# Issuing the second head's decay segment inside the w_out granule, with the matching ScalarE reordering, in the SSD scan

A Trainium2 kernel in raw Bass, reviewed for correctness before it was run.

## The reference

~~~python
import math
import jax, jax.numpy as jnp
from jax import lax
import numpy as np
D_MODEL = 2048
BATCH = 1
SEQ = 256
DEPTH = 1
DEC_BATCH = 8
DEC_SEQ = 8
PAST_LEN = 2048
PAGE_SIZE = 128
D_MIX = 2 * D_MODEL
D_SSM = D_MIX // 2
D_CONV = D_MIX - D_SSM
SSD_HEAD_DIM = 64
SSD_HEADS = D_SSM // SSD_HEAD_DIM
SSD_GROUPS = 4
SSD_REP = SSD_HEADS // SSD_GROUPS
SSD_STATE = 128
SSD_CONV_W = 4
SSD_CHUNK = 128
D_XBC = D_SSM + 2 * SSD_GROUPS * SSD_STATE
CONF_CONV_W = 31
D_FF = 4 * D_MODEL
Z_END = D_SSM
XBC_END = Z_END + D_XBC
DT_END = XBC_END + SSD_HEADS
N_IN = DT_END + 2 * D_CONV
EPS = 1e-6
kernel_name = "hymba_ssd_conformer_sandwich_decoder_step"
def rmsnorm(x, w):
    xf = x.astype(jnp.float32)
    r = lax.rsqrt(jnp.mean(xf * xf, axis=-1, keepdims=True) + EPS)
    return (xf * r).astype(x.dtype) * w
def layernorm(x, w, b):
    xf = x.astype(jnp.float32)
    mu = jnp.mean(xf, axis=-1, keepdims=True)
    var = jnp.mean(jnp.square(xf - mu), axis=-1, keepdims=True)
    return ((xf - mu) * lax.rsqrt(var + EPS)).astype(x.dtype) * w + b
def causal_depthwise_conv(u, buf, w, b):
    ext = jnp.concatenate([buf.astype(u.dtype), u], axis=1)
    ch = u.shape[-1]
    out = lax.conv_general_dilated(ext, w[:, None, :].astype(u.dtype), window_strides=(1,), padding='VALID',
                                   dimension_numbers=('NWC', 'WIO', 'NWC'), feature_group_count=ch)
    new_buf = ext[:, -(w.shape[0] - 1):]
    return out + b, new_buf
def ssd_scan(x, dt, A, B, C, h0):
    b, l = x.shape[:2]
    q = min(SSD_CHUNK, l)
    nc = -(-l // q)
    pad = nc * q - l
    if pad:
        padf = lambda a: jnp.pad(a, [(0, 0), (0, pad)] + [(0, 0)] * (a.ndim - 2))
        x, dt, B, C = padf(x), padf(dt), padf(B), padf(C)
    x = x.reshape(b, nc, q, *x.shape[2:])
    dt = dt.reshape(b, nc, q, *dt.shape[2:])
    B = B.reshape(b, nc, q, *B.shape[2:])
    C = C.reshape(b, nc, q, *C.shape[2:])
    cum = jnp.cumsum(dt * A, axis=2)
    causal = jnp.tril(jnp.ones((q, q), dtype=bool))[None, None, :, :, None, None]
    seg = cum[:, :, :, None] - cum[:, :, None, :]
    Lmat = jnp.exp(jnp.where(causal, seg, -jnp.inf))
    CB = jnp.einsum('bcign,bcjgn->bcijg', C, B)
    W = CB[..., None] * Lmat * dt[:, :, None]
    y_diag = jnp.einsum('bcijgr,bcjgrp->bcigrp', W, x)
    decay_to_end = jnp.exp(cum[:, :, -1:] - cum)
    chunk_states = jnp.einsum('bcjgn,bcjgr,bcjgrp->bcgrpn', B, decay_to_end * dt, x)
    chunk_decay = jnp.exp(cum[:, :, -1])
    def step(h, inp):
        d, s = inp
        return d[..., None, None] * h + s, h
    h_final, h_starts = lax.scan(step, h0, (jnp.moveaxis(chunk_decay, 1, 0), jnp.moveaxis(chunk_states, 1, 0)))
    h_starts = jnp.moveaxis(h_starts, 0, 1)
    y_off = jnp.einsum('bcign,bcgrpn->bcigrp', C, h_starts) * jnp.exp(cum)[..., None]
    y = (y_diag + y_off).reshape(b, nc * q, *x.shape[3:])[:, :l]
    return y, h_final
def mixer(u, h0, ssd_buf, conf_buf, w_in, ssd_conv_w, ssd_conv_b, dt_bias, a_log, d_skip, ssd_norm_w,
          conf_conv_w, conf_conv_b, conf_norm_w, conf_norm_b, w_out):
    b, l, _ = u.shape
    dtype = u.dtype
    proj = u @ w_in
    z = proj[..., :Z_END]
    xbc = proj[..., Z_END:XBC_END]
    dt_raw = proj[..., XBC_END:DT_END]
    glu = proj[..., DT_END:]
    xbc_c, new_ssd_buf = causal_depthwise_conv(xbc, ssd_buf, ssd_conv_w, ssd_conv_b)
    xbc_c = jax.nn.silu(xbc_c)
    xs = xbc_c[..., :D_SSM]
    Bm = xbc_c[..., D_SSM:D_SSM + SSD_GROUPS * SSD_STATE]
    Cm = xbc_c[..., D_SSM + SSD_GROUPS * SSD_STATE:]
    dt = jax.nn.softplus(dt_raw.astype(jnp.float32) + dt_bias.astype(jnp.float32))
    A = -jnp.exp(a_log.astype(jnp.float32))
    x5 = xs.astype(jnp.float32).reshape(b, l, SSD_GROUPS, SSD_REP, SSD_HEAD_DIM)
    y, h_new = ssd_scan(x5, dt.reshape(b, l, SSD_GROUPS, SSD_REP), A.reshape(SSD_GROUPS, SSD_REP),
                        Bm.astype(jnp.float32).reshape(b, l, SSD_GROUPS, SSD_STATE),
                        Cm.astype(jnp.float32).reshape(b, l, SSD_GROUPS, SSD_STATE),
                        h0.astype(jnp.float32).reshape(b, SSD_GROUPS, SSD_REP, SSD_HEAD_DIM, SSD_STATE))
    y = y + d_skip.astype(jnp.float32).reshape(SSD_GROUPS, SSD_REP)[..., None] * x5
    g = y.reshape(b, l, D_SSM) * jax.nn.silu(z.astype(jnp.float32))
    g = g.reshape(b, l, SSD_GROUPS, D_SSM // SSD_GROUPS)
    g = g * lax.rsqrt(jnp.mean(g * g, axis=-1, keepdims=True) + EPS)
    ssd_out = g.reshape(b, l, D_SSM).astype(dtype) * ssd_norm_w
    v = glu[..., :D_CONV] * jax.nn.sigmoid(glu[..., D_CONV:])
    vc, new_conf_buf = causal_depthwise_conv(v, conf_buf, conf_conv_w, conf_conv_b)
    conf_out = jax.nn.silu(layernorm(vc, conf_norm_w, conf_norm_b))
    mix = jnp.concatenate([ssd_out, conf_out], axis=-1) @ w_out
    h_new = h_new.reshape(b, SSD_HEADS, SSD_HEAD_DIM, SSD_STATE).astype(dtype)
    return mix, h_new, new_ssd_buf, new_conf_buf
def trunk(x, st_ssm, st_ssd_conv, st_conf, w_in, ssd_conv_w, ssd_conv_b, dt_bias, a_log, d_skip, ssd_norm_w,
          conf_conv_w, conf_conv_b, conf_norm_w, conf_norm_b, w_out, norm_pre_mix, norm_post_mix,
          norm_pre_mlp, norm_post_mlp, w_up, w_down):
    new_ssm, new_sc, new_cc = [], [], []
    for i in range(DEPTH):
        mix, h_new, sbuf, cbuf = mixer(rmsnorm(x, norm_pre_mix[i]), st_ssm[i], st_ssd_conv[i], st_conf[i],
                                       w_in[i], ssd_conv_w[i], ssd_conv_b[i], dt_bias[i], a_log[i], d_skip[i],
                                       ssd_norm_w[i], conf_conv_w[i], conf_conv_b[i], conf_norm_w[i],
                                       conf_norm_b[i], w_out[i])
        x = x + rmsnorm(mix, norm_post_mix[i])
        hid = jnp.square(jax.nn.relu(rmsnorm(x, norm_pre_mlp[i]) @ w_up[i]))
        x = x + rmsnorm(hid @ w_down[i], norm_post_mlp[i])
        new_ssm.append(h_new)
        new_sc.append(sbuf)
        new_cc.append(cbuf)
    return x, jnp.stack(new_ssm), jnp.stack(new_sc), jnp.stack(new_cc)
def setup_inputs(seed: int = 0) -> dict:
    key = jax.random.key(seed)
    ks = jax.random.split(key, 24)
    nrm = lambda k, s, sc: jax.random.normal(k, s, jnp.float32) * sc
    dt0 = jnp.exp(jax.random.uniform(ks[8], (DEPTH, SSD_HEADS), jnp.float32) * (math.log(0.1) - math.log(0.001)) + math.log(0.001))
    dt_bias = dt0 + jnp.log(-jnp.expm1(-dt0))
    a_log = jnp.log(jax.random.uniform(ks[9], (DEPTH, SSD_HEADS), jnp.float32, 1.0, 16.0))
    return {
        "x_prompt": nrm(ks[0], (BATCH, SEQ, D_MODEL), 1.0),
        "x_sample": nrm(ks[1], (DEC_BATCH, DEC_SEQ, D_MODEL), 1.0),
        "state_ssm": nrm(ks[2], (DEPTH, DEC_BATCH, SSD_HEADS, SSD_HEAD_DIM, SSD_STATE), 0.3),
        "state_ssd_conv": nrm(ks[3], (DEPTH, DEC_BATCH, SSD_CONV_W - 1, D_XBC), 1.0),
        "state_conformer_conv": nrm(ks[4], (DEPTH, DEC_BATCH, CONF_CONV_W - 1, D_CONV), 0.5),
        "w_in": nrm(ks[5], (DEPTH, D_MODEL, N_IN), D_MODEL ** -0.5),
        "ssd_conv_w": nrm(ks[6], (DEPTH, SSD_CONV_W, D_XBC), SSD_CONV_W ** -0.5),
        "ssd_conv_b": nrm(ks[7], (DEPTH, D_XBC), 0.02),
        "dt_bias": dt_bias,
        "a_log": a_log,
        "d_skip": 1.0 + nrm(ks[10], (DEPTH, SSD_HEADS), 0.1),
        "ssd_norm_w": 1.0 + nrm(ks[11], (DEPTH, D_SSM), 0.05),
        "conf_conv_w": nrm(ks[12], (DEPTH, CONF_CONV_W, D_CONV), CONF_CONV_W ** -0.5),
        "conf_conv_b": nrm(ks[13], (DEPTH, D_CONV), 0.02),
        "conf_norm_w": 1.0 + nrm(ks[14], (DEPTH, D_CONV), 0.05),
        "conf_norm_b": nrm(ks[15], (DEPTH, D_CONV), 0.02),
        "w_out": nrm(ks[16], (DEPTH, D_MIX, D_MODEL), D_MIX ** -0.5),
        "norm_pre_mix": 1.0 + nrm(ks[17], (DEPTH, D_MODEL), 0.05),
        "norm_post_mix": 1.0 + nrm(ks[18], (DEPTH, D_MODEL), 0.05),
        "norm_pre_mlp": 1.0 + nrm(ks[19], (DEPTH, D_MODEL), 0.05),
        "norm_post_mlp": 1.0 + nrm(ks[20], (DEPTH, D_MODEL), 0.05),
        "w_up": nrm(ks[21], (DEPTH, D_MODEL, D_FF), D_MODEL ** -0.5),
        "w_down": nrm(ks[22], (DEPTH, D_FF, D_MODEL), D_FF ** -0.5),
    }
def reference(x_prompt, x_sample, state_ssm, state_ssd_conv, state_conformer_conv, w_in, ssd_conv_w, ssd_conv_b,
              dt_bias, a_log, d_skip, ssd_norm_w, conf_conv_w, conf_conv_b, conf_norm_w, conf_norm_b, w_out,
              norm_pre_mix, norm_post_mix, norm_pre_mlp, norm_post_mlp, w_up, w_down):
    weights = (w_in, ssd_conv_w, ssd_conv_b, dt_bias, a_log, d_skip, ssd_norm_w, conf_conv_w, conf_conv_b,
               conf_norm_w, conf_norm_b, w_out, norm_pre_mix, norm_post_mix, norm_pre_mlp, norm_post_mlp,
               w_up, w_down)
    dt_p = x_prompt.dtype
    b = x_prompt.shape[0]
    zero_ssm = jnp.zeros((DEPTH, b, SSD_HEADS, SSD_HEAD_DIM, SSD_STATE), dt_p)
    zero_sc = jnp.zeros((DEPTH, b, SSD_CONV_W - 1, D_XBC), dt_p)
    zero_cc = jnp.zeros((DEPTH, b, CONF_CONV_W - 1, D_CONV), dt_p)
    y_prompt, p_ssm, p_sc, p_cc = trunk(x_prompt, zero_ssm, zero_sc, zero_cc, *weights)
    y_sample, s_ssm, s_sc, s_cc = trunk(x_sample, state_ssm, state_ssd_conv, state_conformer_conv, *weights)
    return (y_prompt, y_sample, p_ssm, p_sc, p_cc, s_ssm, s_sc, s_cc)
_drawn_inputs = setup_inputs
def setup_inputs(seed=0):
    import zlib
    import numpy as np
    out = dict(_drawn_inputs(seed))
    spreads = {}
    factors = {'conf_conv_b': 3.335, 'conf_norm_b': 6.93}
    for name, (base, spread) in spreads.items():
        noise = np.random.default_rng([zlib.crc32(name.encode()), seed]).standard_normal(out[name].shape)
        drawn = base * np.exp(spread * noise) if base else spread * noise
        out[name] = __import__('jax').numpy.asarray(drawn.astype(out[name].dtype))
    for name, factor in factors.items():
        out[name] = (out[name] * factor).astype(out[name].dtype)
    return out
~~~

## The kernel before

This version passed the check below.

Parts that the change does not touch are left out, as marked.

~~~python
from contextlib import ExitStack
import numpy as np
import concourse.bass as bass
from concourse import mybir
F32 = mybir.dt.float32
F32R = mybir.dt.float32r
BF16 = mybir.dt.bfloat16
ALU = mybir.AluOpType
ACT = mybir.ActivationFunctionType
ds = bass.ds
P = 128
D = 2048
NT = D // P
SEQ = 256
NB, DS = 8, 8
TOK = SEQ + NB * DS
HEADS, HD, GROUPS, STATE = 32, 64, 4, 128
D_XBC = D + 2 * GROUPS * STATE
NX = D_XBC // P
TAPS, XTAPS = 31, 4
HALO, XHALO = TAPS - 1, XTAPS - 1
D_FF = 4 * D
COL_Z, COL_XBC, COL_DT, COL_GLU = 0, D, D + D_XBC, D + D_XBC + HEADS
EPS = 1e-6
PEXT = HALO + SEQ
SEXT = HALO + DS
VLEN = PEXT + NB * SEXT
XPEXT = XHALO + SEQ
XSEXT = XHALO + DS
XLEN = XPEXT + NB * XSEXT
VNEW = HALO + NB * DS
XNEW = XHALO + NB * XHALO
R_CONV, R_VEC = 0, 31
R_CB, R_NW, R_NB, R_SSD, R_POSTMIX, R_PREMLP, R_DSKIP, R_POSTMLP = range(31, 39)
NROW = 39
Q_DT, Q_GLU, Q_XBC, Q_Z, Q_WC, Q_WS, Q_MLP = 0, 1, 17, 29, 37, 45, 53
Q_END = Q_MLP + 4 * 16
WS_FIRST = ((0, 0), (0, 1), (1, 0), (1, 1), (0, 2), (1, 2), (0, 3), (1, 3))
OUT_BANKS, COL_BANKS = (4, 5, 6, 0, 1, 2, 3), (7, 0, 1)
OUT_BLOCKS = ((0, 0), (0, 1), (1, 0), (1, 1), (0, 2), (2, 0), (2, 1), (3, 0), (3, 1), (2, 2))
# ... lines 41 to 59 left out
def build(nc, x_prompt, x_sample, state_ssm, state_ssd_conv, state_conf, w_in, ssd_conv_w, ssd_conv_b,
# ... lines 61 to 63 left out
    with ExitStack() as ctx:
        def sem(name):
            return ctx.enter_context(nc.semaphore(name))
        slab = ctx.enter_context(nc.sbuf_tensor("slab", [P, 53200], F32, align_bytes=64))
        base = (int(nc.sbuf_base) - 53200 * 4)
        cursor = [0]
        def place(name, shape, dt=F32, at=None):
            size = int(np.prod(shape[1:])) * (2 if dt == BF16 else 4)
            size = -(-size // 32) * 8
# ... lines 73 to 175 left out
        ps = ctx.enter_context(nc.psum_tensor("ps", [P, 8, 512], F32))
# ... lines 177 to 237 left out
        down_k = w_down2.rearrange("(q k p) n -> p q k n", p=P, k=NT)
        def v_prompt(t, n, lo, hi):
            return vx[:, ds(t, n), lo:hi]
        def v_sample(t, n, lo, hi):
            return vx[:, ds(t, n), PEXT:VLEN].rearrange("p n (b j) -> p n b j", b=NB)[:, :, :, lo:hi]
        def v_sample1(t, lo, hi):
            return vx[:, t, PEXT:VLEN].rearrange("p (b j) -> p b j", b=NB)[:, :, lo:hi]
        def seqs(ap):
# ... lines 246 to 254 left out
        def _(sp):
            sp.dma_start(xn[0:NB * DS, 2, :], x_sample.rearrange("b s d -> (b s) d")).then_inc(x_in[2], 16)
            for c in range(2):
                sp.dma_start(xn[:, c, :], x_prompt[0, c * P:(c + 1) * P, :]).then_inc(x_in[c], 16)
            def load(src, pair, kq, width=256):
                if not (isinstance(pair, int) and pair == 0):
                    sp.wait_ge(lo_done[kq], pair)
                sp.dma_start(raw[:, kq, :, 0:width], src).then_inc(raw_ready[kq], 16)
            for s in range(12):
# ... lines 264 to 335 left out
        def _(pool):
# ... lines 337 to 409 left out
            def split(pair0, i, c):
                pair, kq = pair0 + 2 * i + (c + 2) // 4, (c + 2) % 4
                pool.wait_ge(hi_done, 4 * pair + kq + 1)
                pool.tensor_tensor(wlo[:, kq, :, :], raw[:, kq, :, :], whi[:, kq, :, :].bitcast(F32),
                                   ALU.subtract).then_inc(lo_done[kq], 1)
# ... lines 415 to 541 left out
        def _(act):
            def root(out, mean_square):
                act.activation(out, mean_square, ACT.Sqrt, bias=eps[:, 0:1]).then_inc(rooted, 1)
            def expect_root():
                act.activation(eps[0:1, 1:2], eps[0:1, 0:1], ACT.Sqrt)
            def split(pair, kq, width=256):
                act.wait_ge(raw_ready[kq], 16 * (pair + 1))
                if not (isinstance(pair, int) and pair == 0):
                    act.wait_ge(weights_used, 4 * pair + kq - 3)
                act.activation(whi[:, kq, :, 0:width], raw[:, kq, :, 0:width], ACT.Copy).then_inc(hi_done, 1)
            def ahead(pair0, i, c):
# ... lines 553 to 808 left out
            def store_h(T):
# ... lines 810 to 813 left out
                act.dma_start(p_ssm[0, 0].rearrange("(t e) p n -> (e p) t n", e=2)[:, T], pst[:]
                              ).then_inc(pst_out, 16)
            def decay(T, e):
                act.wait_ge(seg_done, 2 * T + e + 1)
                for c in range(3):
                    lo, hi = c * P, min((c + 1) * P, TOK)
                    last = act.activation(wgt[:, e, lo:hi], ps[:, 3, lo:hi], ACT.Relu, scale=-1.0,
                                          bias=tcol[:, c, ds(2 * T + e, 1)])
                last.then_inc(span_done, 1)
# ... lines 823 to 825 left out
                expect_root()
                act.wait_ge(gn_mm, g + 1)
                act.activation(gss[:, g, :], ps[:, 5, 0:TOK], ACT.Sqrt, bias=eps[:, 0:1], scale=float(GROUPS)
                               ).then_inc(rooted, 1)
            def gate_hi(g):
                act.wait_ge(gn_done, g + 1)
                for t in range(4 * g, 4 * g + 4):
                    act.activation(ghi[:, t, :], zg[:, t, :], ACT.Copy, scale=par[:, t, R_SSD:R_SSD + 1]
                                   ).then_inc(ghi_done, 1)
            def wc(i, final=False):
                for j in range(4):
                    T = 4 * i + j
                    first = isinstance(i, int) and i == 0 and j == 0
                    ahead(Q_WC, i, 2 * j)
                    if j == 0:
                        act.wait_ge(bt_trans, i + 1)
                        act.activation(btok[:], ps[:, 4, 0:384].rearrange("p (c n) -> p c n", c=3), ACT.Copy
                                       ).then_inc(btok_ready, 1)
                    if first:
                        conf_silu(3)
                    else:
                        act.wait_ge(y_done, T)
                    decay(T, 0)
                    act.wait_ge(h0_trans, T + 1)
                    act.activation(h0t[:, 0:4, :], ps[:, 6, :].rearrange("p (b n) -> p b n", b=4), ACT.Copy)
                    act.activation(h0t[:, 4:8, :], ps[:, 7, :].rearrange("p (b n) -> p b n", b=4), ACT.Copy
                                   ).then_inc(h0t_ready, 1)
                    if not first:
                        act.wait_ge(hnew_done, T)
                    if not (final and j == 3):
                        load_h0(T + 1, (j + 1) % 2)
                    if j == 0 and i >= 2:
                        gate_hi(i - 2)
                    if j == 1 and i >= 1:
                        gate_root(i - 1)
                    ahead(Q_WC, i, 2 * j + 1)
                    act.wait_ge(ecb_mm, T + 1)
                    if not first:
                        act.wait_ge(y_read, T)
                    act.activation(ecb[:], ps[:, 2, TOK:512], ACT.Copy).then_inc(ecb_ready, 1)
                    act.wait_ge(pstart_done, T + 1)
                    act.activation(hts[:], ps[:, 4, 384:512], ACT.Copy).then_inc(hts_ready, 1)
                    decay(T, 1)
                    if j % 2:
                        p = j // 2
                        act.wait_ge(weights_used, 4 * (Q_WC + 2 * i + p) + 4)
                        act.activation(mix[:, ds(4 * i + 2 * p, 2), :], gemm_bank(0), ACT.Copy
                                       ).then_inc(read_act, 1)
                    if j == 3 and not final:
                        stage_b(i + 1)
                    if not (final and j == 3):
                        stage_x(T + 1)
                    store_h(T)
            act.wait_ge(dt_ready, 1)
            act.wait_ge(xb_done, 12)
            act.wait_ge(msum_done, 1)
            load_h0(0, 0)
            act.wait_ge(cn_done, 4)
            stage_b(0)
            stage_x(0)
            for i in range(3):
                wc(i)
            wc(3, final=True)
            ahead(Q_WS, 0, 0)
            gate_hi(2)
            for c in range(1, 4):
                ahead(Q_WS, 0, c)
            gate_root(3)
            ahead(Q_WS, 0, 4)
            gate_hi(3)
            for c in range(5, 8):
                ahead(Q_WS, 0, c)
            with act.Fori(1, 4) as i:
                for c in range(8):
                    ahead(Q_WS, i, c)
            expect_root()
            ahead(Q_MLP, 0, 0)
            for n in range(2):
                act.wait_ge(mix_last, n + 1)
# ... lines 905 to 911 left out
            for t in range(NT):
                act.wait_ge(xp_done, t + 1)
                act.activation(ahi[:, t, :], mix[:, t, :], ACT.Copy, scale=par[:, t, R_PREMLP:R_PREMLP + 1]
                               ).then_inc(ahi_done, 1)
                if t % 4 == 3:
# ... lines 917 to 940 left out
            def last_down(i):
                for c in range(8):
# ... lines 943 to 948 left out
                    if c in (0, 4) and 2 * i + c // 4:
# ... lines 950 to 952 left out
                        scaled(2 * r + 1)
            def down(q, i, last=False):
                for c in range(8):
                    if not (last and c >= 6):
# ... lines 957 to 1006 left out
        def _(dve):
            st = Steps(dve_step)
            def split(pair, kq, width=256):
                dve.wait_ge(hi_done, 4 * pair + kq + 1)
                dve.tensor_tensor(wlo[:, kq, :, 0:width], raw[:, kq, :, 0:width],
                                  whi[:, kq, :, 0:width].bitcast(F32), ALU.subtract).then_inc(lo_done[kq], 1)
            def ahead(pair0, i, c, shared=False):
                if shared and c:
                    return
# ... lines 1016 to 1018 left out
            dve.wait_ge(consts, 3)
            def scale_rows(n, c, lo, hi):
                dve.tensor_scalar(xn[0:n, c, lo:hi], xn[0:n, c, lo:hi], ss[0:n, c:c + 1], None, ALU.mult
                                  ).then_inc(xs_done, 1)
# ... lines 1023 to 1134 left out
            CUTS = [30, 30, 26, 22, 18, 13, 9, 4, 0]
# ... lines 1136 to 1154 left out
            CONV_STEPS = 2 * (TAPS - 1) - 1
# ... lines 1156 to 1168 left out
            DT_PARTS = ((0,), (), (1,), (2,), (3,), (4, 5), (6,))
# ... lines 1170 to 1192 left out
            XCONV_STEPS = 2 * (XTAPS - 1) - 1
# ... lines 1194 to 1225 left out
            def normalize(gg):
                dve.wait_ge(weights_used, 4 * (Q_WC - 1) + gg + 1)
                out = cf[:, 4 * gg:4 * gg + 4, :]
                dve.tensor_tensor(out[:, :, 0:SEQ], v_prompt(4 * gg, 4, 0, SEQ), row_p, ALU.mult)
                dve.tensor_tensor(out[:, :, SEQ:TOK].rearrange("p n (b j) -> p n b j", b=NB),
                                  v_sample(4 * gg, 4, 0, DS), row_s, ALU.mult).then_inc(cn_done, 1)
            def conf_act(gg):
                dve.wait_ge(silu_done, gg + 1)
                t = 4 * gg
                out = cf[:, t:t + 4, :]
                dve.tensor_copy(ahi[:, t:t + 4, :], out).then_inc(ahi_done, 4)
                dve.wait_ge(ahi_done, NT + 4 * gg + 4)
                dve.tensor_tensor(alo[:, t:t + 4, :], out, ahi[:, t:t + 4, :].bitcast(F32), ALU.subtract
# ... lines 1239 to 1278 left out
            def wc(i):
                for j in range(4):
                    T = 4 * i + j
# ... lines 1282 to 1368 left out
            def scale_x(g):
                x = xr[:, 4 * g:4 * g + 4, :]
                dve.tensor_tensor(x, x, ps[:, 5, 0:TOK].unsqueeze(1).to_broadcast([P, 4, TOK]), ALU.mult
                                  ).then_inc(q1s_done, 1)
            def ws(i, last=False, scale_from=None):
                for c in range(8):
                    ahead(Q_WS, i, c)
# ... lines 1376 to 1403 left out
            def x1_lo(t):
                dve.wait_ge(ahi_done, 2 * NT + t + 1)
                dve.scalar_tensor_tensor(out=alo[:, t, :], in0=mix[:, t, :],
                                         scalar=par[:, t, R_PREMLP:R_PREMLP + 1],
                                         in1=ahi[:, t, :].bitcast(F32), op0=ALU.mult, op1=ALU.subtract
                                         ).then_inc(act_ready, 1)
            def x1_part(t):
# ... lines 1411 to 1452 left out
            rbb = rb2[:].unsqueeze(1).to_broadcast([P, 2, TOK])
            def hidden(q, i, p, bank, used):
                n = 8 * q + 2 * i + p
                dve.wait_ge(weights_used, used)
                dve.scalar_tensor_tensor(out=rh[:], in0=ps[:, bank:bank + 2, 0:TOK], scalar=0.0, in1=rbb,
                                         op0=ALU.max, op1=ALU.mult).then_inc(rh_done, 1)
                dve.wait_ge(hhi_done, n + 1)
# ... lines 1460 to 1462 left out
            def rescale(g):
                m = mix[:, 4 * g:4 * g + 4, :]
                dve.tensor_tensor(m, m, q1[:].unsqueeze(1).to_broadcast([P, 4, TOK]), ALU.mult
                                  ).then_inc(x1_done, 4)
            def up(q, i, bank0=0, c0=0, x1_from=None):
                for c in range(c0, 8):
                    ahead(q_up(q), i, c)
                    if x1_from is not None and c in (1, 5):
                        rescale(x1_from + c // 4)
                    if c % 4 == 3:
                        p = c // 4
                        hidden(q, i, p, 2 if p else bank0, 4 * (q_up(q) + 2 * i + p) + 4)
            def down(q, i, last=False):
                for c in range(8):
                    if not (last and c >= 6):
# ... lines 1478 to 1492 left out
                        m = ya[:, ds(4 * i + 2 * p, 2), :]
                        dve.tensor_tensor(m, gemm_bank(p), m, ALU.add).then_inc(read_dve, 1)
            hidden(0, 0, 0, 0, 4 * Q_MLP + 7)
            ahead(q_up(0), 1, 2)
            hidden(0, 0, 1, 2, 4 * Q_MLP + 8)
            up(0, 1, bank0=6, c0=3)
            v = st.inc(dve.reciprocal(q1[:], q1[:]))
            dve.wait_ge(dve_step, v)
            up(0, 2, x1_from=0)
            up(0, 3, x1_from=2)
            with dve.Fori(0, 4) as i:
                down(0, i)
            dve.wait_ge(read_act, 44)
            with dve.Fori(1, 3) as q:
                with dve.Fori(0, 4) as i:
                    up(q, i)
                with dve.Fori(0, 4) as i:
                    down(q, i)
                dve.wait_ge(read_dve, 8 * q + 16)
            with dve.Fori(0, 4) as i:
                up(3, i)
            with dve.Fori(0, 3) as i:
                down(3, i)
            down(3, 3, last=True)
            dve.wait_ge(x1_rows, 4)
            for k, (g, c) in enumerate(OUT_BLOCKS):
                if k in (0, 1, 4):
                    dve.wait_ge(col_root, c + 1)
                    dve.reciprocal(rcol[:, c:c + 1], scol[:, c:c + 1]).then_inc(rcol_done, 1)
                    dve.wait_ge(rcol_done, c + 1)
                dve.wait_ge(ot_trans, k + 1)
                rows_out = yo[:, c, 512 * g:512 * g + 512]
                dve.scalar_tensor_tensor(out=rows_out, in0=ps[:, OUT_BANKS[k % 7], :], scalar=rcol[:, c:c + 1],
                                         in1=rows_out, op0=ALU.mult, op1=ALU.add).then_inc(out_done, 1)
        @block.tensor
        def _(pe):
            def granule(pair, kq, bank, hi, lo, tiles=2, by_tile=None):
                pe.wait_ge(lo_done[kq], pair + 1)
                for n in range(tiles):
                    out = ps[:, bank + n, 0:TOK]
                    for k in range(4):
                        kk = 4 * kq + k
                        wh, wl = whi[:, kq, k, n * P:(n + 1) * P], wlo[:, kq, k, n * P:(n + 1) * P]
                        pe.matmul(out, wh, hi[:, kk, :], start=(kk == 0), stop=False)
                        pe.matmul(out, wh, lo[:, kk, :], start=False, stop=False)
                        last = pe.matmul(out, wl, hi[:, kk, :], start=False, stop=(kk == NT - 1))
                    if by_tile and n == 0:
                        last.then_inc(by_tile, 1)
                last.then_inc(weights_used, 1)
            pe.wait_ge(consts, 2)
            pe.wait_ge(pmx_in, 16)
            pe.transpose(ps[:, 4, 480:480 + NT], pmx0[:], ident[0:NT, 0:NT]).then_inc(pmx_trans, 1)
            def keep_warm(n):
                for _ in range(n):
                    pe.matmul(ps[:, 3, 0:TOK], identb[:], cum3[:], start=True, stop=True)
            def turn_rows(t, c):
                return pe.transpose(ps[:, 4 + t % 4, c * P:(c + 1) * P], xn[:, c, t * P:(t + 1) * P], ident[:])
            def turn_x(t):
                if t < 8:
                    pe.wait_ge(x_copied, t - 3)
                else:
                    pe.wait_ge(ahi_done, t - 3)
                for c in range(3):
                    last = turn_rows(t, c)
                last.then_inc(x_trans, 1)
            keep_warm(20)
            pe.wait_ge(pmx_done, 1)
            for c, warm in ((2, 8), (0, 4)):
                pe.wait_ge(xs_done, 2 if c == 2 else 3)
                for t in range(4):
                    turn_rows(t, c)
                keep_warm(warm)
            pe.wait_ge(xs_done, 4)
            for t in range(4):
                turn_rows(t, 1).then_inc(x_trans, 1)
            keep_warm(4)
            pe.wait_ge(xs_done, 5)
            TURNS = {(0, 0): (4,), (0, 1): (5, 6), (1, 0): (7,), (1, 1): (8,), (2, 0): (9,), (2, 1): (10,),
                     (3, 0): (11,), (3, 1): (12,), (4, 0): (13,), (4, 1): (14,), (5, 0): (15,)}
            def first_piece(s, kq, bank, tiles, by_tile=False):
                slot = s % 4
                if s:
                    pe.wait_ge(lo_done[slot], s // 4 + 1)
                else:
                    pe.wait_ge(first_lo, 1)
                for n in range(tiles):
                    for k in range(4):
                        if s == 0 and n == 0 and k == 2:
                            pe.wait_ge(lo_done[slot], 1)
                        kk = 4 * kq + k
                        if by_tile and n == 0:
                            pe.wait_ge(act_ready, kk + 1)
                        cols = slice(n * P, (n + 1) * P) if s < 8 else slice(0, HEADS)
                        out = ps[0:P if s < 8 else HEADS, bank + n, 0:TOK]
                        wh, wl = whi[:, slot, k, cols], wlo[:, slot, k, cols]
                        pe.matmul(out, wh, ahi[:, kk, :], start=(kk == 0), stop=False)
                        pe.matmul(out, wh, alo[:, kk, :], start=False, stop=False)
                        last = pe.matmul(out, wl, ahi[:, kk, :], start=False, stop=(kk == NT - 1))
                    if n == tiles - 1:
                        last.then_inc(weights_used, 1)
                    for t in TURNS.get((s, n), ()):
# ... lines 1594 to 1596 left out
            for kq in range(4):
                for p in range(2):
                    first_piece(2 * kq + p, kq, 2 * p, 2, by_tile=(p == 0))
            pe.wait_ge(par_in, 16 * 10)
            pe.wait_ge(dsk_done, 1)
# ... lines 1602 to 1641 left out
            def glu(i):
                second = isinstance(i, int) and i == 1
                for p in range(2):
# ... lines 1645 to 1648 left out
                    for kq in range(4):
                        granule(Q_GLU + 2 * i + p, kq, 2 * p, ahi, alo)
                        c = 4 * p + kq
                        if second:
# ... lines 1653 to 1672 left out
            def xbc(i):
                first = isinstance(i, int) and i == 0
                for p in range(2):
# ... lines 1676 to 1679 left out
                    for kq in range(4):
                        granule(Q_XBC + 2 * i + p, kq, 2 * p, ahi, alo)
                        if p == 1 and kq == 0:
                            turn_v(7) if first else turn_xw(i - 1)
            xbc(0)
            with pe.Fori(1, 6) as i:
                xbc(i)
            def z(i, tail=False):
                for p in range(2):
                    pe.wait_ge(read_act, 20 + 2 * i + p - 1)
                    for kq in range(4):
                        granule(Q_Z + 2 * i + p, kq, 2 * p, ahi, alo)
                        if isinstance(i, int) and i == 0 and p == 1 and kq == 0:
                            turn_xw(5)
# ... lines 1694 to 1710 left out
            def scan_front(i, j):
                T = 4 * i + j
                first = isinstance(i, int) and i == 0 and j == 0
                if j == 0:
# ... lines 1715 to 1725 left out
                    for c, off in enumerate((0, P, TOK - P)):
                        hi = min((c + 1) * P, TOK)
                        last = pe.matmul(ps[:, 2, c * P:hi], bt[:, off:off + P], xb[:, NT + GROUPS + i, c * P:hi],
                                         start=True, stop=True)
                    last.then_inc(cb_done, 1)
                    pe.wait_ge(btok_ready, i + 1)
                else:
                    pe.wait_ge(pst_done, T)
                pe.wait_ge(xst_ready, T + 1)
                for c, off in enumerate((0, P, TOK - P)):
                    last = pe.transpose(ps[:, 4, c * P:(c + 1) * P], xst[:, off:off + P], ident[:])
                last.then_inc(xtile_trans, 1)
                segment(T, 0, first)
                pe.wait_ge(h0_in[j % 2], 16 * (2 * i + j // 2 + 1))
                if not first:
                    pe.wait_ge(hnew_done, T)
                for b in range(NB):
                    last = pe.transpose(ps[:, 6 + b // 4, (b % 4) * P:(b % 4 + 1) * P], h0[:, j % 2, b, :],
                                        ident[:])
                last.then_inc(h0_trans, 1)
                if j == 1 and i:
                    gate_mean(i - 1)
            def gate_mean(g):
                pe.wait_ge(gss_done, g + 1)
                pe.wait_ge(y_read, 4 * g + 5 if g < 3 else NT)
                pe.matmul(ps[:, 5, 0:TOK], mean1[:], gss[:, g, :], start=True, stop=True).then_inc(gn_mm, 1)
            def segment(T, e, first):
                if not (first and e == 0):
                    pe.wait_ge(exp_done, 2 * T + e)
                pe.matmul(ps[:, 3, 0:TOK], sel[:, ds(2 * T + e, 1)].to_broadcast([P, P]), cum3[:],
                          start=True, stop=True).then_inc(seg_done, 1)
            def within():
                for c in range(3):
                    lo, hi = c * P, min((c + 1) * P, TOK)
                    for e in range(2):
                        last = pe.matmul(ps[e * HD:(e + 1) * HD, 5, lo:hi], xd[:, c, e * HD:(e + 1) * HD],
                                         wgt[:, e, lo:hi], start=True, stop=True)
                return last
            def scan_back(i, j):
                T = 4 * i + j
                first = isinstance(i, int) and i == 0 and j == 0
                segment(T, 1, first)
                if not first:
                    pe.wait_ge(ecb_ready, T)
                pe.wait_ge(selt_ready, T + 1)
                pe.wait_ge(mixw_done, 2 * T + 1)
                pe.matmul(ps[:, 2, TOK:512], selt[:].rearrange("p h d -> p (h d)"),
                          ecum3[:, P:TOK], start=True, stop=True).then_inc(ecb_mm, 1)
                pe.wait_ge(xd_ready, T + 1)
                pe.wait_ge(btok_ready, i + 1)
                pe.matmul(ps[:, 4, 384:512], btok[:, 0, :], xdd[:, 0, :], start=True, stop=True
                          ).then_inc(pstart_done, 1)
                if not first:
                    pe.wait_ge(y_read, T)
                if j == 1 and i:
                    pe.wait_ge(rooted, 2 + i)
                pe.wait_ge(h0t_ready, T + 1)
                pe.wait_ge(bm_ready, i + 1)
                for h in range(2):
                    own_rows = slice(64 + 32 * h, 96 + 32 * h)
                    pe.matmul(ps[:, 6 + h, :], xdd[own_rows, 2, :], bm[own_rows, 4 * h:4 * h + 4, :],
                              start=True, stop=True)
                pe.wait_ge(hts_ready, T + 1)
                pe.matmul(ps[:, 5, TOK:448], hts[:], xb[:, NT + GROUPS + i, P:SEQ], start=True, stop=True)
                for c in range(2):
                    last = pe.matmul(ps[:, 4, c * P:(c + 1) * P], xdd[:, c, :], btok[:, c, :], start=True, stop=True)
                last.then_inc(st_done, 1)
                for b in range(NB):
                    for e in range(4):
                        quarter = slice(e * P // 4, (e + 1) * P // 4)
                        pe.matmul(ps[quarter, 5, 448 + DS * b:456 + DS * b], h0t[:, b, quarter],
                                  xb[:, NT + GROUPS + i, SEQ + DS * b:SEQ + DS * (b + 1)], start=True, stop=True)
                pe.wait_ge(mixw_done, 2 * T + 2)
                within().then_inc(y_done, 1)
            def wc(i):
                first = isinstance(i, int) and i == 0
                for j in range(4):
                    p, kq = j // 2, 2 * (j % 2)
                    if first and j < 2:
                        pe.wait_ge(act_ready, NT + 4 * kq + 4)
                    if kq == 0:
                        pe.wait_ge(read_act, 28 + 2 * i + p if not first or p else 27)
                    granule(Q_WC + 2 * i + p, kq, 0, ahi, alo)
                    scan_front(i, j)
                    if first and j < 2:
                        pe.wait_ge(act_ready, NT + 4 * kq + 8)
                    granule(Q_WC + 2 * i + p, kq + 1, 0, ahi, alo)
                    scan_back(i, j)
            for i in range(4):
                wc(i)
            def piece(s, slot, kq, bank, hi, lo, first=False):
                pe.wait_ge(lo_done[slot], s // 4 + 1)
                for n in range(2):
                    out = ps[:, bank + n, 0:TOK]
                    for k in range(4):
                        kk = 4 * kq + k
                        if first and n == 0:
                            pe.wait_ge(act_ready, 2 * NT + kk + 1)
                        wh, wl = whi[:, slot, k, n * P:(n + 1) * P], wlo[:, slot, k, n * P:(n + 1) * P]
                        pe.matmul(out, wh, hi[:, kk, :], start=(kk == 0), stop=False)
                        pe.matmul(out, wh, lo[:, kk, :], start=False, stop=False)
                        last = pe.matmul(out, wl, hi[:, kk, :], start=False, stop=(kk == NT - 1))
                last.then_inc(weights_used, 1)
            def gemm(pair0, i, hi, lo, counts, operand=None):
                for p in range(2):
                    for s, v in counts(p):
                        pe.wait_ge(s, v)
                    for kq in range(4):
                        if operand and p == 0:
                            pe.wait_ge(operand[0], operand[1] + operand[2] * (kq + 1))
                        granule(pair0 + 2 * i + p, kq, 2 * p, hi, lo)
            for s in range(8):
                p, kq = WS_FIRST[s]
                if s == 0:
                    pe.wait_ge(read_act, 36)
                if s == 2:
                    pe.wait_ge(mixw_done, 2 * NT)
                    pe.wait_ge(ecb_ready, NT)
                if s == 3:
                    gate_mean(3)
                pe.wait_ge(gact_ready, 4 * kq + 4)
                piece(4 * Q_WS + s, s % 4, kq, 2 * p, ghi, glo)
            pe.wait_ge(sdiag_done, 1)
# ... lines 1849 to 1853 left out
            with pe.Fori(1, 3) as i:
                gemm(Q_WS, i, ghi, glo, lambda p: [(read_dve, 8 + 2 * i + p - 1)])
            for p in range(2):
                pe.wait_ge(read_dve, 8 + 6 + p - 1)
                for kq in range(4):
                    granule(Q_WS + 6 + p, kq, 2 * p, ghi, glo, by_tile=mix_tile if p and kq == 3 else None)
            pe.wait_ge(acc_done, 1)
            pe.matmul(ps[:, 4, 0:TOK], mean1[:], acc2[:, 0, :], start=True, stop=False)
            for n in range(2):
                pe.wait_ge(sqm_done, n + 1)
                last = pe.matmul(ps[:, 4, 0:TOK], mean1[:], sqm[:, n, :], start=False, stop=(n == 1))
            last.then_inc(rms_mm, 1)
            pe.wait_ge(hnew_done, NT)
# ... lines 1867 to 1869 left out
            def up0(q, counts):
                gemm(q_up(q), 0, ahi, alo, counts)
            def rms_x1():
                pe.wait_ge(acc_done, 2)
# ... lines 1874 to 1877 left out
            for kq in range(4):
# ... lines 1879 to 1881 left out
                for k in range(4):
                    kk = 4 * kq + k
                    pe.wait_ge(act_ready, 2 * NT + kk + 1)
                    for p in range(2):
                        slot = 2 * (kq % 2) + p
                        for n in range(2):
                            wh, wl = whi[:, slot, k, n * P:(n + 1) * P], wlo[:, slot, k, n * P:(n + 1) * P]
                            out = ps[:, 2 * p + n, 0:TOK]
                            pe.matmul(out, wh, ahi[:, kk, :], start=(kk == 0), stop=False)
                            pe.matmul(out, wh, alo[:, kk, :], start=False, stop=False)
                            last = pe.matmul(out, wl, ahi[:, kk, :], start=False, stop=(kk == NT - 1))
                        if k == 3:
                            last.then_inc(weights_used, 1)
            for kq in range(4):
                if kq == 1:
                    rms_x1()
                granule(Q_MLP + 2, kq, 6, ahi, alo)
            pe.wait_ge(rh_done, 2)
            for kq in range(4):
                granule(Q_MLP + 3, kq, 2, ahi, alo)
            with pe.Fori(2, 4) as i:
                gemm(q_up(0), i, ahi, alo, lambda p: [(rh_done, 2 * i + p - 1)])
            gemm(q_down(0), 0, hhi, hlo, lambda p: [(rh_done, 7 + p)], (hid_ready, 0, 2))
            with pe.Fori(1, 4) as i:
                gemm(q_down(0), i, hhi, hlo, lambda p: [(read_act, 36 + 2 * i + p - 1)])
            def quarter(q, last_read):
                gemm(q_up(q), 0, ahi, alo, last_read)
                with pe.Fori(1, 4) as i:
                    gemm(q_up(q), i, ahi, alo, lambda p: [(rh_done, 8 * q + 2 * i + p - 1)])
                gemm(q_down(q), 0, hhi, hlo, lambda p: [(rh_done, 8 * q + 7 + p)], (hid_ready, 8 * q, 2))
                if q < 3:
                    with pe.Fori(1, 4) as i:
                        gemm(q_down(q), i, hhi, hlo, lambda p: [(read_dve, 8 + 8 * q + 2 * i + p - 1)])
            def turn_x1(g):
                pe.wait_ge(x1_done, NT)
# ... lines 1917 to 1923 left out
                last.then_inc(x1_trans, 1)
            quarter(1, lambda p: [(read_act, 43 + p)])
            quarter(2, lambda p: [(read_dve, 15 + p)])
            quarter(3, lambda p: [(read_dve, 23 + p)])
            turn_x1(0)
            for i in range(1, 4):
                for p in range(2):
                    pe.wait_ge(read_dve, 32 + 2 * i + p - 1)
                    for kq in range(4):
                        if i == 3 and p and kq == 3:
                            break
                        granule(q_down(3) + 2 * i + p, kq, 2 * p, hhi, hlo)
                    if p == 0:
                        turn_x1(i)
            pe.wait_ge(lo_done[3], q_down(3) + 8)
            for n in range(2):
                for k in range(4):
                    kk = 12 + k
                    wh, wl = whi[:, 3, k, n * P:(n + 1) * P], wlo[:, 3, k, n * P:(n + 1) * P]
                    pe.matmul(ps[:, 2 + n, 0:TOK], wh, hhi[:, kk, :], start=False, stop=False)
                    pe.matmul(ps[:, 2 + n, 0:TOK], wh, hlo[:, kk, :], start=False, stop=False)
                    last = pe.matmul(ps[:, 2 + n, 0:TOK], wl, hhi[:, kk, :], start=False, stop=(kk == NT - 1))
                last.then_inc(tile_used, 1)
            def mean_rows(squares, first, stop):
# ... lines 1948 to 1954 left out
            def turn_out(k):
# ... lines 1956 to 1958 left out
                for h in range(2 if c == 2 else 1):
                    for n in range(4):
                        t = 4 * (g + h) + n
                        rows, lo = (slice(0, P), c * P) if c < 2 else (slice(64 * h, 64 * h + 64), SEQ)
                        out = ps[rows, OUT_BANKS[k % 7], n * P:(n + 1) * P]
                        tile = yw[t // 12][:, t % 12, lo:lo + rows.stop - rows.start]
# ... lines 1965 to 1974 left out
            pe.wait_ge(sqm_done, 4)
            mean_rows(sqm[:, 1, :], False, True).then_inc(rms_mm, 1)
            turn_out(1)
            turn_out(2)
# ... lines 1979 to 1984 left out
_INS = ["x_prompt", "x_sample", "state_ssm", "state_ssd_conv", "state_conformer_conv", "w_in", "ssd_conv_w",
# ... lines 1986 to 1988 left out
_OUTS = [(1, SEQ, D), (NB, DS, D), (1, 1, HEADS, HD, STATE), (1, 1, XHALO, D_XBC), (1, 1, HALO, D),
         (1, NB, HEADS, HD, STATE), (1, NB, XHALO, D_XBC), (1, NB, HALO, D)]
def kernel(**inputs):
# ... lines 1992 to 1995 left out
    for name in _INS:
        a = np.ascontiguousarray(inputs[name])
        arrays[f"in_{name}"] = a
        args.append(nc.dram_tensor(f"in_{name}", a.shape, mybir.dt.from_np(a.dtype), kind="ExternalInput").ap())
    for i, shape in enumerate(_OUTS):
        args.append(nc.dram_tensor(f"out_{i}", shape, F32, kind="ExternalOutput").ap())
    args.append(nc.dram_tensor("x_transposed", (P, NT * TOK), F32, kind="Internal").ap())
# ... lines 2003 to 2006 left out
~~~

## The change

Each scan step `T` handles two heads, and the second head's chain of segment matmul, Relu/Exp decay and weight mixing sits late in the step. The change issues `segment(T, 1, ...)` between the two output tiles of the second `Q_WC` granule through a new `between` hook. On ScalarE, `decay(T, 1)` now comes before the `ecb` and `hts` copies. The second head's decay then overlaps the GEMM's second tile, so TensorE should wait less before `within()`.

~~~diff
--- before.py
+++ after.py
@@ -858,15 +858,15 @@
                         gate_hi(i - 2)
                     if j == 1 and i >= 1:
                         gate_root(i - 1)
                     ahead(Q_WC, i, 2 * j + 1)
+                    decay(T, 1)
                     act.wait_ge(ecb_mm, T + 1)
                     if not first:
                         act.wait_ge(y_read, T)
                     act.activation(ecb[:], ps[:, 2, TOK:512], ACT.Copy).then_inc(ecb_ready, 1)
                     act.wait_ge(pstart_done, T + 1)
                     act.activation(hts[:], ps[:, 4, 384:512], ACT.Copy).then_inc(hts_ready, 1)
-                    decay(T, 1)
                     if j % 2:
                         p = j // 2
                         act.wait_ge(weights_used, 4 * (Q_WC + 2 * i + p) + 4)
                         act.activation(mix[:, ds(4 * i + 2 * p, 2), :], gemm_bank(0), ACT.Copy
@@ -1525,9 +1525,9 @@
                 dve.scalar_tensor_tensor(out=rows_out, in0=ps[:, OUT_BANKS[k % 7], :], scalar=rcol[:, c:c + 1],
                                          in1=rows_out, op0=ALU.mult, op1=ALU.add).then_inc(out_done, 1)
         @block.tensor
         def _(pe):
-            def granule(pair, kq, bank, hi, lo, tiles=2, by_tile=None):
+            def granule(pair, kq, bank, hi, lo, tiles=2, by_tile=None, between=None):
                 pe.wait_ge(lo_done[kq], pair + 1)
                 for n in range(tiles):
                     out = ps[:, bank + n, 0:TOK]
                     for k in range(4):
@@ -1537,8 +1537,10 @@
                         pe.matmul(out, wh, lo[:, kk, :], start=False, stop=False)
                         last = pe.matmul(out, wl, hi[:, kk, :], start=False, stop=(kk == NT - 1))
                     if by_tile and n == 0:
                         last.then_inc(by_tile, 1)
+                    if between and n == 0:
+                        between()
                 last.then_inc(weights_used, 1)
             pe.wait_ge(consts, 2)
             pe.wait_ge(pmx_in, 16)
             pe.transpose(ps[:, 4, 480:480 + NT], pmx0[:], ident[0:NT, 0:NT]).then_inc(pmx_trans, 1)
@@ -1763,9 +1765,8 @@
                 return last
             def scan_back(i, j):
                 T = 4 * i + j
                 first = isinstance(i, int) and i == 0 and j == 0
-                segment(T, 1, first)
                 if not first:
                     pe.wait_ge(ecb_ready, T)
                 pe.wait_ge(selt_ready, T + 1)
                 pe.wait_ge(mixw_done, 2 * T + 1)
@@ -1808,9 +1809,10 @@
                     granule(Q_WC + 2 * i + p, kq, 0, ahi, alo)
                     scan_front(i, j)
                     if first and j < 2:
                         pe.wait_ge(act_ready, NT + 4 * kq + 8)
-                    granule(Q_WC + 2 * i + p, kq + 1, 0, ahi, alo)
+                    T = 4 * i + j
+                    granule(Q_WC + 2 * i + p, kq + 1, 0, ahi, alo, between=lambda: segment(T, 1, False))
                     scan_back(i, j)
             for i in range(4):
                 wc(i)
             def piece(s, slot, kq, bank, hi, lo, first=False):
~~~

## The check

The check is the build for the chip, then a run in the instruction-level simulator with its race detector on. The run must end, and the outputs must be finite and agree with the reference within bounds. The ways it can end:

A. it passes
B. a data race: two accesses to the same memory (SBUF, PSUM or DRAM) that nothing orders, a PSUM bank conflict among them
C. a semaphore race: a wait that different increments can meet, or an increment or clear that is not ordered with a wait and can change what the wait sees
D. deadlock or hang: instructions wait on each other for ever, whether the build finds the cycle, the simulator stops, or the run times out
E. NaN or inf turns up in an output or on the way
F. wrong values: finite, but they differ from the reference by more than the check allows
G. a read of memory that was never written or still holds another tile's data, or an access out of bounds
H. the build refuses the kernel: no space, an operand or instruction that the hardware rules do not allow, or a check of the builder such as low-precision accumulation
I. the chip stops the program with an error

## The review, before the run

**Deadlock.** TensorE now runs the first tile of granule `kq + 1`, then `segment(T, 1)`, the second tile and `scan_back`. The segment waits for `exp_done >= 2T+1`. ScalarE's `decay(T, 0)` supplies that count, needing `seg_done 2T+1`, `y_done T` and, on the first step, `conf_silu(3)`. ScalarE then waits for `seg_done 2T+2` where it used to wait for `ecb_mm T+1`, which lies later on TensorE. No cycle is added. At T=0 the counts are exp_done 1, then seg_done 2, then exp_done 2.

**Granule bookkeeping.** `between()` runs only at `n == 0`, and `last` is reassigned by tile 1, so `weights_used` still rises once, after the final weight read. The lambda is called at once, so `T` is right. Passing `first=False` is harmless because the exemption in `segment` also needs `e == 0`.

**Banks 0, 1 and 3.** The granule accumulates in banks 0 and 1. The segment's `start=True` touches only bank 3, so no open group loses its bits. Bank 3 is rewritten only after `exp_done 2T+1`, once ScalarE has read the first segment. The next segment waits for `exp_done 2T+2`.

**`wgt[:, 1]`.** Its previous reader is `within()` of T-1. `act.wait_ge(y_done, T)` precedes `decay(T, 0)`, so the earlier write is covered.

**Bank 4, `hts`, `ecb`.** TensorE still waits for `hts_ready T+1` before the state matmuls. ScalarE still waits for `y_read T` before overwriting `ecb`. Neither is weakened.

**Bank 2.** This deserves the least trust. `scan_front` puts CB in `ps[:, 2, 0:TOK]` once per group; `scan_back` puts `ecb_mm` in `ps[:, 2, TOK:512]` of the same bank every step. TensorE guards that second write with `pe.wait_ge(mixw_done, 2*T + 1)`. The ecb product takes `selt` and `ecum3` and no mixed weights, so this wait looks like a bank guard: VectorE's mixing of head 0 apparently reads CB from bank 2. The later `pe.wait_ge(mixw_done, 2*NT)` before reusing banks 2 and 3 agrees.

For head 1 there was no explicit guard. The old order supplied it: `exp_done 2T+2` came after ScalarE's `ecb` copy, which came after `ecb_mm`. Head 1's mixing therefore could not meet the TensorE write or the ScalarE read.

The change removes that implied order. At T=0, `exp_done` can reach 2 while TensorE is still on tile 1. VectorE may then start the second mixing. TensorE needs only `mixw_done >= 1` to issue `ecb_mm`, and ScalarE then reads `ps[:, 2, TOK:512]`. VectorE's read of columns 0:320 is ordered against neither access to columns 320:512. Disjoint columns do not help: the Trainium skill's PSUM page says two engines on one bank and quadrant collide, reads against reads included. Waiting for `mixw_done 2T+2` before `ecb_mm` would restore the order.

Two things could save it. The omitted VectorE body of `wc` might copy masked CB to SBUF once per group, so the mixing never reads bank 2. It might also wait for `ecb_ready`, `st_done` or similar before the second mixing. The per-step value `2*T + 1` argues against the first, and the old order made the second unnecessary.

**Numerics, shapes and space.** The same operations run on the same data with no new buffer. Values should not change unless the collision corrupts them.

A 0.38, B 0.51, C 0.02, D 0.04, E 0.01, F 0.02, G 0.01, H 0.01, I 0.00

Forecast: B.

## The result

The version failed with a data race.

~~~text
PsumBankConflict: PSUM bank conflict (core 0): DVE READ(ps) and the earlier PE WRITE(ps) both use PSUM bank 2, partitions 0-31, and nothing orders them: the earlier instruction is PE instruction #3765 and engine DVE is only synchronized with PE instructions through #3752. Two engines may not access one 2048-byte PSUM bank within the same 32-partition quadrant at the same time, reads included and whether or not their bytes overlap (here partitions 0-127 on PE and 0-127 on DVE): the bank is one single-ported RAM per partition and the hardware does not arbitrate. On trn2 the NEFF runs to completion and NRT reports TRAINIUM_NC_ERROR_TYPE_PSUM_COLLISION (NRT_EXEC_COMPLETED_WITH_ERR, code 1004), a colliding read can return corrupted data and a colliding Activation or DVE write is mostly dropped; measured for every pairing of a PE write, an Activation read or write and a DVE read or write in one block, clean across quadrants and across banks. Order the two with a semaphore wait, or put them on different banks. (neuron-cc's scheduler fences such pairs, in a pass concourse does not run; Tile serializes the accesses to each PSUM bank.)
Prior Instruction I-10404 :  PE Matmult wait:S[mixw_done]>=1 out=[dt.float32@ps_set+1344:[[4096, 128], [1, 192]]] in=[dt.bfloat16@ecum3_96_set+128:[[320, 128], [1, 192]], dt.bfloat16@selt_104_set:[[128, 128], [1, 128]]] start_tensor_calc=True stop_tensor_calc=True tile_size=(128, 128) tile_position=(0, 0)  update:S[ecb_mm]++1
Current Instruction I-6969 : DVE TensorTensor wait:S[exp_done]>=2 out=[dt.float32@wgt_122_set+320:[[640, 128], [1, 320]]] in=[dt.float32@ps_set+1024:[[4096, 128], [1, 320]], dt.float32@wgt_122_set+320:[[640, 128], [1, 320]]] op=AluOpType.mult  update:S[mixw_done]++1
~~~

## The repair

A later version passed the same check. Against the failing version:

~~~diff
--- before.py
+++ after.py
@@ -853,23 +853,23 @@
                     if not first:
                         act.wait_ge(hnew_done, T)
                     if not (final and j == 3):
                         load_h0(T + 1, (j + 1) % 2)
                     if j == 0 and i >= 2:
                         gate_hi(i - 2)
                     if j == 1 and i >= 1:
                         gate_root(i - 1)
                     ahead(Q_WC, i, 2 * j + 1)
-                    decay(T, 1)
                     act.wait_ge(ecb_mm, T + 1)
                     if not first:
                         act.wait_ge(y_read, T)
                     act.activation(ecb[:], ps[:, 2, TOK:512], ACT.Copy).then_inc(ecb_ready, 1)
+                    decay(T, 1)
                     act.wait_ge(pstart_done, T + 1)
                     act.activation(hts[:], ps[:, 4, 384:512], ACT.Copy).then_inc(hts_ready, 1)
                     if j % 2:
                         p = j // 2
                         act.wait_ge(weights_used, 4 * (Q_WC + 2 * i + p) + 4)
                         act.activation(mix[:, ds(4 * i + 2 * p, 2), :], gemm_bank(0), ACT.Copy
                                        ).then_inc(read_act, 1)
                     if j == 3 and not final:
                         stage_b(i + 1)
@@ -1757,27 +1757,29 @@
                 pe.matmul(ps[:, 3, 0:TOK], sel[:, ds(2 * T + e, 1)].to_broadcast([P, P]), cum3[:],
                           start=True, stop=True).then_inc(seg_done, 1)
             def within():
                 for c in range(3):
                     lo, hi = c * P, min((c + 1) * P, TOK)
                     for e in range(2):
                         last = pe.matmul(ps[e * HD:(e + 1) * HD, 5, lo:hi], xd[:, c, e * HD:(e + 1) * HD],
                                          wgt[:, e, lo:hi], start=True, stop=True)
                 return last
-            def scan_back(i, j):
-                T = 4 * i + j
-                first = isinstance(i, int) and i == 0 and j == 0
-                if not first:
+            def spans(T):
+                segment(T, 1, False)
+                if T:
                     pe.wait_ge(ecb_ready, T)
                 pe.wait_ge(selt_ready, T + 1)
                 pe.wait_ge(mixw_done, 2 * T + 1)
                 pe.matmul(ps[:, 2, TOK:512], selt[:].rearrange("p h d -> p (h d)"),
                           ecum3[:, P:TOK], start=True, stop=True).then_inc(ecb_mm, 1)
+            def scan_back(i, j):
+                T = 4 * i + j
+                first = isinstance(i, int) and i == 0 and j == 0
                 pe.wait_ge(xd_ready, T + 1)
                 pe.wait_ge(btok_ready, i + 1)
                 pe.matmul(ps[:, 4, 384:512], btok[:, 0, :], xdd[:, 0, :], start=True, stop=True
                           ).then_inc(pstart_done, 1)
                 if not first:
                     pe.wait_ge(y_read, T)
                 if j == 1 and i:
                     pe.wait_ge(rooted, 2 + i)
                 pe.wait_ge(h0t_ready, T + 1)
@@ -1805,19 +1807,19 @@
                     if first and j < 2:
                         pe.wait_ge(act_ready, NT + 4 * kq + 4)
                     if kq == 0:
                         pe.wait_ge(read_act, 28 + 2 * i + p if not first or p else 27)
                     granule(Q_WC + 2 * i + p, kq, 0, ahi, alo)
                     scan_front(i, j)
                     if first and j < 2:
                         pe.wait_ge(act_ready, NT + 4 * kq + 8)
                     T = 4 * i + j
-                    granule(Q_WC + 2 * i + p, kq + 1, 0, ahi, alo, between=lambda: segment(T, 1, False))
+                    granule(Q_WC + 2 * i + p, kq + 1, 0, ahi, alo, between=lambda: spans(T))
                     scan_back(i, j)
             for i in range(4):
                 wc(i)
             def piece(s, slot, kq, bank, hi, lo, first=False):
                 pe.wait_ge(lo_done[slot], s // 4 + 1)
                 for n in range(2):
                     out = ps[:, bank + n, 0:TOK]
                     for k in range(4):
                         kk = 4 * kq + k
~~~

## Which parts matter

Each of these was run through the same check:

- only the part of the repair at lines 862 to 862 (from `decay(T, 1)`) of the failing version: deadlocked ("DeadlockException: Deadlock detected! / simulate(): machine quiescent with 30 timeline(s) still parked — deadlock: /   core 0 I-10353: parked on DeviceAcquire { device: Engine { engine: PE, component: WAIT_STAGE }, role: OTHER, parts: DeviceParts { mask: 65535, mode: 0 } }")
- only the part of the repair at lines 867 to 867 (from `act.wait_ge(pstart_done, T + 1)`) of the failing version: failed with a data race ("RaceCondition: Single-core race (core 0) / WRITE(wgt_122) without proper synchronization with prior op WRITE(wgt_122) which is Activation instruction #445, but this WRITE is only synchronized with Activation instructions through #444. / Prior Instruction I-2457 : ACT Activation wait:S[span_done]>=2 out=[dt.float32@wgt_122_set+320:[[640, 128], [1, 320]]] in=[dt.float32@wgt_122_set+320:[[640, 128], [1, 320]], 0, -1, 0] func=ActivationFunctionType.Exp  update:S[exp_done]++1")
- only the part of the repair at lines 1775 to 1775 (from `pe.wait_ge(xd_ready, T + 1)`) of the failing version: deadlocked ("DeadlockException: Deadlock detected! / simulate(): machine quiescent with 43 timeline(s) still parked — deadlock: /   core 0 I-10410: parked on DeviceAcquire { device: Engine { engine: PE, component: WAIT_STAGE }, role: OTHER, parts: DeviceParts { mask: 65535, mode: 0 } }")
- the repair without its part at lines 862 to 862 (from `decay(T, 1)`) of the failing version: failed with a data race ("RaceCondition: Single-core race (core 0) / WRITE(wgt_122) without proper synchronization with prior op WRITE(wgt_122) which is Activation instruction #445, but this WRITE is only synchronized with Activation instructions through #444. / Prior Instruction I-2457 : ACT Activation wait:S[span_done]>=2 out=[dt.float32@wgt_122_set+320:[[640, 128], [1, 320]]] in=[dt.float32@wgt_122_set+320:[[640, 128], [1, 320]], 0, -1, 0] func=ActivationFunctionType.Exp  update:S[exp_done]++1")
- the repair without its part at lines 867 to 867 (from `act.wait_ge(pstart_done, T + 1)`) of the failing version: deadlocked ("DeadlockException: Deadlock detected! / simulate(): machine quiescent with 30 timeline(s) still parked — deadlock: /   core 0 I-10353: parked on DeviceAcquire { device: Engine { engine: PE, component: WAIT_STAGE }, role: OTHER, parts: DeviceParts { mask: 65535, mode: 0 } }")
- the repair without its part at lines 1814 to 1814 (from `granule(Q_WC + 2 * i + p, kq + 1, 0, ahi, alo, between=lambda: segment`) of the failing version: deadlocked ("DeadlockException: Deadlock detected! / simulate(): machine quiescent with 48 timeline(s) still parked — deadlock: /   core 0 I-10410: parked on DeviceAcquire { device: Engine { engine: PE, component: WAIT_STAGE }, role: OTHER, parts: DeviceParts { mask: 65535, mode: 0 } }")

## Why

**The fault.** By reading, it lies in the ScalarE move, and the TensorE move widens the gap. On ScalarE, `decay(T, 1)` was lifted above `act.wait_ge(ecb_mm, T + 1)` and the copy of `ps[:, 2, TOK:512]`. On TensorE, `segment(T, 1, False)` went into the granule through `between`, while the matmul that raises `ecb_mm` stayed behind in `scan_back`.

**What the tool names.** Both operands are in bank 2.
- Offset 1344 is 2·512 + 320, so the TensorE write is the `ecb_mm` matmul into columns 320:512.
- Offset 1024 is the start of bank 2, so the VectorE read covers columns 0:320. It multiplies them into `wgt` at +320, the second head's half.
- `mixw_done>=1` is `2 * T + 1` and `exp_done>=2` is the second head's count, both at T = 0.

**Why nothing orders them.** TensorE's `pe.wait_ge(mixw_done, 2 * T + 1)` puts its write after head 0's mixing only. Head 1's mixing waits for `exp_done` 2T+2.

In the passing version that count came from a `decay(T, 1)` standing after the `ecb` copy, which waits for `ecb_mm`. The VectorE read was thereby ordered after the TensorE write.

In the failing version the latest TensorE instruction that the count depends on is the segment matmul. Between that segment and `ecb_mm` lie the twelve matmuls of tile 1 (4 k-steps of 3). The tool's 3752 and 3765 differ by 13, which fits if bare waits are not numbered: the segment is the last matmul VectorE is known to follow, and `ecb_mm` is the thirteenth after it.

**The repair.** `decay(T, 1)` goes back behind the `ecb` copy, ahead of the `hts` copy. The chain is again `ecb_mm`, the `ecb` copy, `decay(T, 1)`, `exp_done` 2T+2, then VectorE's read. This covers the TensorE write and ScalarE's own read of bank 2. It is a real ordering, not a silenced check.

`spans(T)` moves `ecb_mm` with its waits to directly after the segment, inside the granule. This lets ScalarE pass `ecb_mm`, and so start the second decay, without first waiting for tile 1. By reading, this half is about overlap rather than the conflict.

**Runs of parts.** These split single moves in half, so they show how the edits interlock.
- Line 862 alone, or the repair without 867, leaves no `decay(T, 1)`. VectorE's second mixing waits for `exp_done` 2T+2, which nothing raises; TensorE later waits for `mixw_done` 2T+2 before `within()`. Both runs deadlocked.
- Line 867 alone, or the repair without 862, runs `decay(T, 1)` twice. The tool reported a write–write race on `wgt`.
- Line 1775 alone redefines `scan_back` without the `ecb_mm` matmul. The repair without 1814 never calls `spans`. In both, `ecb_mm` is never raised. On ScalarE the wait for `ecb_mm` precedes the `hts` copy. On TensorE the wait for `hts_ready` precedes the later matmuls. So TensorE waits for ScalarE, which waits for a matmul never issued. Both runs deadlocked.

**Not settled.** Lines 862 and 867 together, without the TensorE edits, were not run; by the chain above they should restore the order between the two named accesses. Waiting for `mixw_done` 2T+2 before `ecb_mm`, as the review proposed, was not run either. The parked instructions I-10353 and I-10410 are not matched to source lines here.

## On a chip

Yes, if the two accesses overlap in time: the Trainium skill's PSUM page reports that different engines on one bank and quadrant raise `PSUM_COLLISION` even at disjoint columns, with the run ending in status 1004 and colliding reads mostly returning wrong data. Here that could corrupt the head-1 weights. Whether this kernel's timing would make them overlap on a given run is not shown.

## The review in hindsight

The review was right in letter and in place. The deciding step was to ask what `pe.wait_ge(mixw_done, 2*T + 1)` protects. Since the ecb product takes no mixed weights, the wait looked like a guard on bank 2, which pointed to VectorE's mixing reading that bank every step although its code was left out.

From there it found that for head 1 "there was no explicit guard" and that "The old order supplied it". It then stated the pair the tool later named, at T=0: VectorE's read of columns 0:320 against the TensorE write to 320:512.

It left A at 0.38 for two possibilities in the omitted VectorE code. Both were fair to hold open, and the tool message rules them out: the mixing does read `ps` at +1024, and VectorE is synchronised with TensorE only through #3752.

The lines it closed as safe (granule counts, bank 3, `wgt`, the absence of a cycle) are not contradicted by the run of the failing version.

## What to carry to other kernels

When an instruction is moved earlier within one engine's stream, list every order that its old position gave to other engines through the semaphore it raises. A wait further down the chain can be the only thing separating two engines on one PSUM bank. Check PSUM by bank and quadrant rather than by column: a producer that shares a bank with an operand read twice needs an order against both reads, and a guard that counts only the first leaves the second to some other order, which has to be found and kept.
